# A change to a kernel

A Trainium2 kernel in raw Bass. Each change is traced through the code before it is run; then its result is given, and at the end why.

## The inputs

From the reference program:

~~~python
D_MODEL = 1024
BATCH = 1
SEQ = 512
DEPTH = 2
DEC_BATCH = 1
DEC_SEQ = 256
PAST_LEN = 128
HEAD_DIM = 64
N_ATT_HEADS = 8
N_KV_HEADS = 2
ATT_WIDTH = N_ATT_HEADS * HEAD_DIM
KV_WIDTH = N_KV_HEADS * HEAD_DIM
WINDOW = 128
BLOCK = 128
ROT_DIM = HEAD_DIM // 4
ROPE_THETA = 500000.0
MLSTM_WIDTH = D_MODEL - ATT_WIDTH
N_MLSTM_HEADS = 4
MLSTM_HEAD_DIM = MLSTM_WIDTH // N_MLSTM_HEADS
CHUNK = 128
CONV_WIDTH = 3
MIX_WIDTH = ATT_WIDTH + MLSTM_WIDTH
OFF_AQ = 0
OFF_AK = OFF_AQ + ATT_WIDTH
OFF_AV = OFF_AK + KV_WIDTH
OFF_MQ = OFF_AV + KV_WIDTH
OFF_MK = OFF_MQ + MLSTM_WIDTH
OFF_MV = OFF_MK + MLSTM_WIDTH
OFF_MO = OFF_MV + MLSTM_WIDTH
OFF_G = OFF_MO + MLSTM_WIDTH
N_GATE_COLS = 4 * N_MLSTM_HEADS
IN_WIDTH = OFF_G + N_GATE_COLS
N_MEM = 256
N_X_HEADS = 4
X_HEAD_DIM = D_MODEL // N_X_HEADS
N_EXPERTS = 16
N_GROUPS = 4
EXPERTS_PER_GROUP = N_EXPERTS // N_GROUPS
TOP_K = 2
D_FF_EXPERT = 512
MOE_BLOCK = 128
ALPHA = (2.0 * DEPTH) ** 0.25
BETA = (8.0 * DEPTH) ** -0.25
~~~

The reference program's inputs, by name, type and shape:

~~~text
x_prompt: float32 [1, 512, 1024]
x_sample: float32 [1, 256, 1024]
mem_prompt: float32 [1, 256, 1024]
mem_sample: float32 [1, 256, 1024]
w_in: float32 [2, 1024, 2832]
gate_bias: float32 [2, 16]
conv_w: float32 [2, 3, 1024]
conv_b: float32 [2, 1024]
attn_sink: float32 [2, 8]
attn_norm_g: float32 [2, 512]
mlstm_norm_g: float32 [2, 512]
w_out: float32 [2, 1024, 1024]
ln1_g: float32 [2, 1024]
ln1_b: float32 [2, 1024]
wq_mem: float32 [2, 1024, 1024]
wkv_mem: float32 [2, 1024, 2048]
wo_mem: float32 [2, 1024, 1024]
ln2_g: float32 [2, 1024]
ln2_b: float32 [2, 1024]
router_w: float32 [1024, 16]
router_bias: float32 [16]
w_gate: float32 [2, 16, 1024, 512]
w_up: float32 [2, 16, 1024, 512]
w_down: float32 [2, 16, 512, 1024]
ln3_g: float32 [2, 1024]
ln3_b: float32 [2, 1024]
~~~

## The kernel

This version passes the check below. Parts that the changes do not touch are left out, as marked.

~~~python
from contextlib import ExitStack
from collections import namedtuple
import numpy as np
import concourse.bass as bass
from concourse import mybir
F32 = mybir.dt.float32
F32R = mybir.dt.float32r
I32 = mybir.dt.int32
U32 = mybir.dt.uint32
ALU = mybir.AluOpType
ACT = mybir.ActivationFunctionType
AX = mybir.AxisListType
P = 128
DEPTH = 2
D = 1024
KD = D // P
SEQS = (512, 256)
T = sum(SEQS)
NC = T // P
CHUNKS = tuple(n // P for n in SEQS)
BASE = (0, CHUNKS[0])
# ... lines 22 to 25 left out
GRP = NH // NKV
# ... lines 27 to 33 left out
OFF_K, OFF_MQ, OFF_MK, OFF_MV, OFF_MO, OFF_G = 512, 768, 1280, 1792, 2304, 2816
U_Q, U_MQ, U_MK, U_MV, U_MO = range(0, 10, 2)
NG = 16
NMEM = 256
# ... lines 38 to 40 left out
NE = 16
# ... lines 42 to 44 left out
BLOCKS = (2 * T - NE) // P + NE
XBLOCKS = BLOCKS + 2
EXPERT_ROWS = T
EXPERT_BLOCKS = EXPERT_ROWS // P
ID_COLS = 16
# ... lines 50 to 53 left out
C_ID, C_STRICT, C_ONES, C_MASK = 0, 128, 256, 384
# ... lines 55 to 60 left out
C_STEP = C_FWD + 5
# ... lines 62 to 68 stand in the diff
SW_DIR = 1280
HALF_UNIT = 256
# ... lines 71 to 82 left out
def constants():
# ... lines 84 to 102 left out
    c[:, C_STEP:C_STEP + NC] = P * np.arange(NC)
# ... lines 104 to 110 stand in the diff
          + [(name, c, h) for name in ("v", "o") for h in range(2) for c in range(NC)])
# ... lines 112 to 116 left out
             + [("wo", 0, c) for c in range(2, NC)] + [("wo", q, c) for q in range(1, 4) for c in range(NC)])
# ... lines 118 to 125 stand in the diff
    "x_loaded",
# ... lines 127 to 149 left out
    "yl_ready",
    "yr_ready",
    "y_stored",
# ... lines 153 to 159 stand in the diff
    s = SEQ_OF[c]
    lo, hi = max(c - 1, BASE[s]), min(c + 1, BASE[s] + CHUNKS[s] - 1)
    return lo, hi - lo + 1, (lo - c + 1) * P
def tile_plan(layer, used):
    place, used, turn = {}, list(used), {}
    def add(key, banks):
        b = banks[turn.get(banks, 0) % len(banks)]
        turn[banks] = turn.get(banks, 0) + 1
        place[key] = (b, used[b])
        used[b] += 1
    every = tuple(range(8))
    for name, c in FIRST[layer]:
# ... lines 172 to 177 stand in the diff
        add((k,), every)
# ... lines 179 to 209 left out
    for key in OUT_ORDER:
# ... lines 211 to 216 left out
        for key in keys:
# ... lines 218 to 226 left out
    for i in range(12):
# ... lines 228 to 230 left out
        if i % 4 == 3:
            for m in range(4):
                add(("ox", i // 4, m), (3, 4))
            if i // 4:
                for c in (2 * (i // 4) - 2, 2 * (i // 4) - 1):
# ... lines 236 to 243 stand in the diff
    TILES.append(plan)
    USES_BEFORE_EXPERTS.append(uses)
# ... lines 246 to 256 left out
def build_program(nc, x_prompt, x_sample, memory, w_kvg, w_in, gate_bias, conv_w, conv_b, attn_sink,
# ... lines 258 to 262 left out
    slot_tokens = nc.dram_tensor("slot_tokens", [NE * EXPERT_ROWS, ID_COLS], F32).ap()
    slots_y = nc.dram_tensor("slots_y", [BLOCKS * P, D], F32).ap()
    with ExitStack() as ctx:
        def sb(name, cols, dt=F32):
            return ctx.enter_context(nc.sbuf_tensor(name, [P, cols], dt))
        def sem(name):
            s = ctx.enter_context(nc.semaphore(name))
            return s
        now = [0]
        dve_steps, dve_signals, act_steps, act_signals = [0], {}, [0], {}
        banks = [ctx.enter_context(nc.psum_tensor(f"bank{i}", [P, 512], F32)) for i in range(8)]
        def sb_both(name, cols):
            with nc.sbuf_tensor(name, [P, cols], F32) as plain:
                pass
            return plain, ctx.enter_context(nc.sbuf_tensor(name + "_parts", [P, cols], F32R))
# ... lines 278 to 282 left out
        y_t, y_parts = sb_both("mixed", NC * D)
        y = y_t[:, :].rearrange("p (c d) -> p c d", c=NC)
        mix, mix_parts = sb_both("mixer_region", M_ALL)
        z, z_parts = sb_both("scratch", Z_ALL)
        rrow = sb("running_max_rows", T)
# ... lines 288 to 298 left out
        st = sb("small", 120)
        block_tokens = sb("block_tokens", ID_COLS)
        ident = cst[:, C_ID:C_ID + P]
# ... lines 302 to 356 left out
        lng = z[:, 0:D]
        lnb = z[:, D:2 * D]
        xb = xt_t[:, 0:1024]
# ... lines 360 to 364 left out
        yb = xt_t[:, 3584:4608]
        zero_rows = y[:, NC - 1, ATT:D]
        r_at = [0]
        def rt(n, dt=F32):
            a = y_t[:, r_at[0]:r_at[0] + n]
            r_at[0] += n
            return a if dt == F32 else a.bitcast(dt)
        NS_ = NC * NE
        r_s, r_sel, r_gs, r_m, r_w, r_t1 = rt(NS_), rt(NS_), rt(24), rt(NS_), rt(NS_), rt(NS_)
        r_beat, r_beat2 = rt(256), rt(256)
        r_rank, r_gr, r_sum = rt(NS_), rt(24), rt(NC)
        r_before = rt(2 * NE)
        r_nb, r_end, r_start, r_slot = rt(NE), rt(NE), rt(NE), rt(NS_)
# ... lines 378 to 397 stand in the diff
        router_loaded = sem("router_loaded")
# ... lines 399 to 403 left out
        turned = sem("turned_high_part_ready")
# ... lines 405 to 407 left out
        combined = sem("lower_outputs_combined")
# ... lines 409 to 412 left out
        drained = [sem(f"drained{b}") for b in range(8)]
# ... lines 414 to 435 left out
        ln_var = sem("ln_variance_ready")
        ln_rstd = sem("ln_rstd_ready")
        x_ready = sem("x_ready")
# ... lines 439 to 441 left out
        tokens_loaded = sem("token_numbers_loaded")
        slots_ready = sem("slots_ready")
# ... lines 444 to 449 stand in the diff
# ... lines 450 to 456 left out
        def tile_filled(eng, key):
            b, use = TILES[now[0]][key]
            eng.wait_ge(filled[b], use + 1)
        def tile_drained(eng, key):
            b, use = TILES[now[0]][key]
            eng.wait_ge(drained[b], use + 1)
        def bank_of(key):
            return banks[TILES[now[0]][key][0]]
        def drain_sem(key):
            return drained[TILES[now[0]][key][0]]
# ... lines 467 to 486 left out
        with nc.Block() as block:
            @block.sync
            def _(sp):
                now[0] = 0
                x_src = x_prompt[0].rearrange("(c p) d -> p c d", p=P)
# ... lines 492 to 499 stand in the diff
                load_half(sp, 0, "mk0")
                sp.dma_start(cst[:, P:C_ALL], consts[:, P:C_ALL]).then_inc(consts_loaded, 16)
# ... lines 502 to 504 left out
                for l in range(DEPTH):
                    now[0] = l
                    moe = experts[l]
                    for name, _ in UNITS[SLOTS:]:
                        n = UNIT[name]
                        tile_filled(sp, UNITS[n - SLOTS][1])
                        if name == "wo2":
# ... lines 512 to 514 left out
                            else:
                                kept = x_home.rearrange("(c p) d -> p c d", p=P)
                                x_src = kept[:, 0:2, :], kept[:, 2:4, :], kept[:, 4:6, :]
                            for i in range(3):
                                sp.dma_start(x[:, 2 * i:2 * i + 2, :], x_src[i]).then_inc(x_back, 16)
                        load_half(sp, l, name)
# ... lines 521 to 527 stand in the diff
# ... lines 528 to 541 left out
                    def save_x(c):
                        sp.wait_ge(x_ready, 12 * l + NC + c + 1)
                        sp.dma_start(x_rows[c * P:(c + 1) * P, :], x[:, c, :]).then_inc(x_saved, 16)
# ... lines 545 to 550 stand in the diff
                    load_up(0, 1, moe.ur_loaded)
                    tile_filled(sp, ("wx", NC - 1, 1))
# ... lines 553 to 592 left out
            def _(pool):
                nc.gpsimd.memset(zero_rows, 0.0).then_inc(zeros_made, 1)
                for l in range(DEPTH):
                    now[0] = l
                    moe = experts[l]
                    tile_filled(pool, ("kvg", NC - 1))
# ... lines 599 to 618 left out
                    by_block = slot_tokens.rearrange("(b p) n -> b p n", p=P)
                    def load_tokens(at):
                        row = pool.value_load(r_row[0:1, at], min_val=0, max_val=NE * EXPERT_BLOCKS - 1)
                        nc.gpsimd.dma_start(block_tokens[:, :], by_block[row, :, :]).then_inc(moe.ids_loaded, 16)
                    def gather_block():
                        nc.gpsimd.indirect_dma_start(
# ... lines 625 to 669 stand in the diff
                            pool.wait_ge(ln_scaled, c + 1)
                            nc.gpsimd.tensor_tensor(x[:, c, :], x[:, c, :], lnb, ALU.add).then_inc(x_out, 1)
            @block.scalar
            def _(act):
                for l in range(DEPTH):
# ... lines 675 to 677 left out
                    def step(ins):
                        steps[0] += 1
                        ins.then_inc(act_done, 1)
                        act.wait_ge(act_done, steps[0])
                    signals = act_signals
                    def own(sem_):
                        signals[sem_.name] = signals.get(sem_.name, 0) + 1
                        act.wait_ge(sem_, signals[sem_.name])
# ... lines 686 to 688 left out
                    def drain_copy(key, out, cols, parts=P):
                        tile_filled(act, key)
                        nc.scalar.activation(out, bank_of(key)[0:parts, 0:cols], ACT.Copy).then_inc(drain_sem(key), 1)
                        tile_drained(act, key)
# ... lines 693 to 727 left out
                    if l == 0:
                        for c in range(NC + 2):
                            if c < NC:
                                for h in range(2):
# ... lines 732 to 739 stand in the diff
                        split("mk0")
                        act.wait_ge(consts_loaded, 16)
                    drain_copy(("gi",), rows[:, 0, 0:512], 512, 8)
# ... lines 743 to 990 left out
                    if l < DEPTH - 1:
                        load_rows(l + 1)
# ... lines 993 to 1003 stand in the diff
                                                 ACT.Copy).then_inc(moe.xT_high_ready, 1)
# ... lines 1005 to 1012 stand in the diff
                        act.wait_ge(moe.hTl_filled, b + 1)
                        nc.scalar.activation(hbT[:, 0:2, :], banks[4][:, 0:256].rearrange("p (k t) -> p k t", k=2), ACT.Copy).then_inc(moe.hTl_ready, 1)
                        if not last:
                            act.wait_ge(moe.xT_filled, 2 * b + 4)
# ... lines 1017 to 1022 stand in the diff
                            now[0] = l + 1
                            split("q0")
# ... lines 1025 to 1033 stand in the diff
                            now[0] = l
                        if not last:
                            split_part(1, moe.gb_loaded, b + 2)
                            split_part(2, moe.ul_loaded, b + 2)
# ... lines 1038 to 1046 stand in the diff
                    act.preload_act_table_set("natural_log_exp_and_others")
                    for c in range(NC + 2):
                        if l < DEPTH - 1 and 1 <= c <= NC:
# ... lines 1050 to 1067 left out
            def _(dve):
                for l in range(DEPTH):
# ... lines 1070 to 1072 left out
                    def step(ins):
                        steps[0] += 1
                        ins.then_inc(dve_done, 1)
                        dve.wait_ge(dve_done, steps[0])
                    signals = dve_signals
                    def own(sem_):
                        signals[sem_.name] = signals.get(sem_.name, 0) + 1
                        dve.wait_ge(sem_, signals[sem_.name])
# ... lines 1081 to 1116 left out
                    if l == 0:
                        for c in range(NC + 2):
                            if c < NC:
# ... lines 1120 to 1127 stand in the diff
                                drain_kvg(c - 2)
# ... lines 1129 to 1134 left out
                    tile_drained(dve, ("kvg", NC - 1))
# ... lines 1136 to 1334 left out
                    def ln_stats(i, c):
                        o = 40 + 2 * (i % 2)
                        b = st[:, 70:82]
                        v.bn_stats(b[:, 0:6], x[:, c, 0:512])
                        step(v.bn_stats(b[:, 6:12], x[:, c, 512:D]))
                        v.bn_aggr(st[:, o:o + 2], b).then_inc(ln_var, 1)
                        own(ln_var)
# ... lines 1342 to 1350 stand in the diff
                    def residual_half(c, name, h):
                        key = (name, c, h)
                        tile_filled(dve, key)
                        xh = x[:, c, 512 * h:512 * h + 512]
# ... lines 1355 to 1460 left out
                        tile_drained(dve, ("rl", g))
# ... lines 1462 to 1479 left out
                    def place(g):
# ... lines 1481 to 1491 left out
                        step(v.tensor_reduce(sb_, by_chunk(t1, n), AX.X, ALU.max))
                        v.tensor_copy(slot_ids[:, NC + c0:NC + c0 + n], sb_)
# ... lines 1494 to 1499 stand in the diff
                        raw, lo, hi = expert_part(i)
                        dve.wait_ge(moe.high_ready, halves)
                        v.tensor_tensor(lo, raw, hi.bitcast(F32), ALU.subtract).then_inc(moe.low_ready, 1)
                    def low_block_xT(b):
                        for h in range(2):
                            dve.wait_ge(moe.xT_high_ready, 2 * b + h + 1)
                            ins = v.tensor_tensor(xbT_lo[:, 4 * h:4 * h + 4, :], banks[h][:, :].rearrange("p (k t) -> p k t", k=4),
                                                  xbT_hi[:, 4 * h:4 * h + 4, :].bitcast(F32), ALU.subtract)
                        ins.then_inc(moe.xT_ready, 1)
# ... lines 1509 to 1511 left out
                    residual_ln(NC + 4, 4, "wx")
                    choose(0)
                    residual_half(5, "wx", 0)
# ... lines 1515 to 1525 stand in the diff
                    choose(2)
                    place(2)
# ... lines 1528 to 1542 left out
                    v.tensor_scalar(r_be, r_be, float(NE - 1), None, ALU.min)
                    step(v.tensor_reduce(r_first, cmp2, AX.X, ALU.max))
                    step(v.tensor_tensor(r_first, block, r_first, ALU.subtract))
# ... lines 1546 to 1556 stand in the diff
                    step(v.tensor_tensor(by_chunk(r_slot, NC), by_chunk(r_slot, NC), to_chunks(r_move, NC), ALU.add))
                    step(v.tensor_tensor(r_t1, r_slot, r_m, ALU.mult))
                    step(v.tensor_reduce(sb_, by_chunk(r_t1, NC), AX.X, ALU.max))
# ... lines 1560 to 1569 left out
                    for a, s_ in ((0, sa), (1, sb_)):
# ... lines 1571 to 1581 stand in the diff
                        v.tensor_tensor(hb[:, 0:256], gact[:, 0:256], banks[3][:, 0:256], ALU.mult).then_inc(moe.hl_done, 1)
                        dve.wait_ge(moe.u_filled, b + 2)
                        v.tensor_tensor(hb[:, 256:512], gact[:, 256:512], banks[7][:, 0:256], ALU.mult).then_inc(moe.h_done, 1)
# ... lines 1585 to 1588 left out
                        else:
                            now[0] = l + 1
# ... lines 1591 to 1602 stand in the diff
                            dve.wait_ge(moe.y_filled, 2 * b + 3)
                            v.tensor_copy(yb[:, 512:D], banks[6][:, :]).then_inc(moe.yr_ready, 1)
                            low_part(2, 4 * b + 7)
                            low_part(3, 4 * b + 8)
# ... lines 1607 to 1619 stand in the diff
                    def gain(c):
                        xc, o = x[:, c, :], 40 + 2 * (c % 2)
                        return v.scalar_tensor_tensor(out=xc, in0=xc, scalar=st[:, o:o + 1], in1=lng,
                                                      op0=ALU.subtract, op1=ALU.mult)
                    def shift(c):
                        xc, o = x[:, c, :], 40 + 2 * (c % 2)
# ... lines 1626 to 1633 left out
                    if l < DEPTH - 1:
                        for c in range(NC):
                            combine(c)
                            if c:
# ... lines 1638 to 1643 stand in the diff
# ... lines 1644 to 1657 left out
            def _(pe):
                for l in range(DEPTH):
                    now[0] = l
                    moe = experts[l]
                    def take(key):
                        b, use = TILES[now[0]][key]
                        if use:
                            pe.wait_ge(drained[b], use)
                        return banks[b]
                    def done(ins, key):
# ... lines 1668 to 1673 stand in the diff
# ... lines 1674 to 1700 left out
                            tile_drained(pe, ("xn", c, 0))
                            tile_drained(pe, ("xn", c, 1))
# ... lines 1703 to 1715 left out
# ... lines 1716 to 1721 stand in the diff
                        pe.wait_ge(consts_loaded, 16)
                    tile_drained(pe, ("kvg", NC - 1))
# ... lines 1724 to 1842 left out
                            tile_drained(pe, ("st", gg, n - 1))
# ... lines 1844 to 1967 left out
                    for key in ROUTER_ORDER:
                        if key[0] == "wx":
# ... lines 1970 to 1977 stand in the diff
                            for c in range(c0, c0 + n):
                                for h in range(2):
                                    tile_drained(pe, ("x3", c, h))
# ... lines 1981 to 1984 left out
                        else:
# ... lines 1986 to 1999 left out
                            if g == 2:
                                out = ps[:, NE:2 * NE]
# ... lines 2002 to 2025 stand in the diff
# ... lines 2026 to 2041 left out
                        for k in range(2):
# ... lines 2043 to 2050 stand in the diff
                        ins.then_inc(moe.hT_filled, 1)
                        pe.wait_ge(moe.yl_ready, b + 1)
# ... lines 2053 to 2061 left out
                            ins.then_inc(moe.y_filled, 1)
# ... lines 2063 to 2068 stand in the diff
                sp.wait_ge(out_stored, 16 * NC)
# ... lines 2070 to 2079 left out
    kvg = np.concatenate([w_in[..., OFF_K:OFF_MQ], w_in[..., OFF_G:]], axis=-1)
# ... lines 2081 to 2106 left out
~~~

## The check

Each version is built for the chip and then run in the instruction-level simulator with its race detector on. The run must end, and the outputs must be finite and agree with the reference within bounds. A version can fail by a data race, a semaphore race, a deadlock, NaN or inf, wrong values, a read of memory that it has not written, or a refusal by the build. The simulator fills memory that was never written with NaN and refuses most reads of bytes that still belong to an earlier tile.

## Change 1, to the kernel above

~~~diff
--- before.py
+++ after.py
@@ -62,7 +62,8 @@
 C_IOTA = C_STEP + NC
 C_BASE = C_IOTA + XBLOCKS
 C_ALL = C_BASE + NE
-C_ROWS = C_ALL + NC * ID_COLS
+C_PICK = C_ALL + NC * ID_COLS
+C_ROWS = C_PICK + P
 M_QT, M_KT, M_KV, M_CONV = 0, 3072, 3840, 5376
 M_V = M_CONV + 8 * T
 M_ALL = M_V + NC * MH * (MD + 1)
@@ -104,7 +105,8 @@
     c[:, C_IOTA:C_IOTA + XBLOCKS] = np.arange(XBLOCKS)
     c[:, C_BASE:C_BASE + NE] = EXPERT_ROWS * np.arange(NE)
     tokens = (p[:, None] + P * np.arange(NC)[None, :]).astype(np.int32)
-    c[:, C_ALL:] = np.repeat(tokens, ID_COLS, axis=1).view(np.float32)
+    c[:, C_PICK:] = p
+    c[:, C_ALL:C_PICK] = np.repeat(tokens, ID_COLS, axis=1).view(np.float32)
     return c
 GROUP_ORDER = [(c, n) for c in range(NC) for n in range(NKV)]
 STREAM = ([("cv", 4 + j, s) for j in range(4) for s in range(2)] + [("cv", j, s) for j in range(4) for s in range(2)]
@@ -118,8 +120,8 @@
 QUARTERS = [[("km", 2 * q), ("km", 2 * q + 1)] for q in range(4)] + [[("vm", q, 0), ("vm", q, 1)] for q in range(4)]
 ROUTER_PARTS = ((0, 4), (4, 1), (5, 1))
 ROUTER_ORDER = ([("wx", 4, 0), ("wx", 4, 1)] + [("x3", c, h) for c in range(4) for h in range(2)] + [("rl", 0), ("wx", 5, 0),
-                ("x3", 4, 0), ("x3", 4, 1), ("rl", 1), ("rk", 0), ("wx", 5, 1), ("rk", 1), ("x3", 5, 0), ("x3", 5, 1),
-                ("rl", 2), ("rk", 2)])
+                ("x3", 4, 0), ("x3", 4, 1), ("rl", 1), ("rk", 0), ("wx", 5, 1), ("rk", 1), ("b0", (0, 1, 2)), ("x3", 5, 0), ("x3", 5, 1),
+                ("rl", 2), ("b0", (3, 4)), ("rk", 2), ("b0", (5,))])
 ExpertSems = namedtuple("ExpertSems", [
     "ids_loaded",
     "gather_turn",
@@ -153,7 +155,11 @@
     "all_stored"])
 FIRST = ([("xn", 0), ("xn", 1), ("kvg", 0), ("kvg", 1), ("xn", 2), ("q", 0), ("q", 1), ("xn", 3)]
          + [e for c in range(2, NC) for e in ([("kvg", c), ("q", c)] + ([("xn", c + 2)] if c + 2 < NC else []))],
-         [e for c in range(NC + 1) for e in ([("xn", c)] if c < NC else []) + ([("kvg", c - 1), ("q", c - 1)] if c else [])])
+         [("sp", c) for c in range(3)]
+         + [e for c in range(NC + 1) for e in ([("xn", c)] if c < NC else []) + ([("kvg", c - 1), ("q", c - 1)] if c else [])
+            + ([("sp", c + 2)] if 1 <= c <= 3 else [])])
+SPREAD_BANKS = ((0, 1), (2, 3), (6, 7), (2, 3), (6, 7), (2, 3))
+LAST_SPREAD_BANKS = ((0, 1), (2, 3), (4, 7), (5, 6), (0, 1), (2, 3))
 def slot_tiles(i):
     return STREAM[STARTS[i]:STARTS[i + 1]] if 0 <= i < 12 else []
 def keys_of(c):
@@ -172,6 +178,9 @@
         if name == "xn":
             for h in range(2):
                 add(("xn", c, h), every)
+        elif name == "sp":
+            for h in range(2):
+                add(("sp", c, h), (SPREAD_BANKS[c][h],))
         else:
             add((name, c), every)
     for k in ("gi", "gf", "gs", "kt0", "kt1"):
@@ -236,8 +245,17 @@
                     for h in range(2):
                         add(("wx", c, h), (5, 6, 7))
     for key in ROUTER_ORDER:
+        if key[0] == "b0":
+            if key[1][0] == 0:
+                add(("b0", 0), (5,))
+                add(("b0", 1), (6,))
+            continue
         add(key, {"wx": (5, 6, 7), "x3": (0, 1, 2), "rl": (4,), "rk": (3,)}[key[0]])
-    return place, used
+    uses = list(used)
+    for c in range(NC):
+        for h in range(2):
+            add(("sq", c, h), (LAST_SPREAD_BANKS[c][h],))
+    return place, uses
 TILES, USES_BEFORE_EXPERTS = [], []
 for layer in range(DEPTH):
     plan, uses = tile_plan(layer, USES_BEFORE_EXPERTS[-1] if layer else [0] * 8)
@@ -378,20 +396,25 @@
         r_cmp, r_cmp2 = rt(XBLOCKS * NE), rt(XBLOCKS * NE)
         r_be, r_bei, r_first, r_row = rt(XBLOCKS), rt(XBLOCKS, I32), rt(XBLOCKS), rt(XBLOCKS, I32)
         r_nbi = rt(1, I32)
-        r_lasti = rt(1, I32)
+        r_first_slot, r_last_slot, r_gw_stored = rt(1), rt(NC), rt(NC)
         r_slots = rt(2 * NC)
         slot_ids = rt(2 * NC, I32)
         r_move = rt(NE)
         gw = y_t[:, NC * D - ATT:NC * D - ATT + 2 * NC]
         y_ids = y_t[:, NC * D - ATT + 2 * NC:NC * D - ATT + 4 * NC].bitcast(I32)
         tokens = rrow[:, 0:NC * ID_COLS].rearrange("p (c n) -> p c n", c=NC)
-        early = [mix[:, 12800:13824], z[:, 2048:3072]] + [y_t[:, 2560 + i * D:2560 + i * D + D] for i in range(3)]
-        def late(c):
-            at = c * D
-            at += 0 if at < M_KT else M_CONV - M_KT
-            return mix[:, at:at + D]
-        gathered_early = [sem(f"lower_outputs_gathered{c}") for c in range(NC)]
-        gathered = [sem(f"upper_outputs_gathered{c}") for c in range(NC)]
+        early = [mix[:, 12800:13824], z[:, 2048:3072], y_t[:, 3584:4608], y_t[:, 4608:5632], xb]
+        spread_rows = [y_t[:, 2560 + c * P:2560 + c * P + P] for c in range(NC)]
+        last_yb = mix[:, M_CONV:M_CONV + D]
+        spread_t = mix[:, M_CONV + D:M_CONV + D + NC * P]
+        spread = [spread_t[:, c * P:c * P + P] for c in range(NC)]
+        pick = [y_t[:, 2560 + c * P:2560 + c * P + P] for c in range(NC)]
+        first_x = y_t[:, 3584:4608]
+        slot_numbers = y_t[:, 3328:3456]
+        gathered = [sem(f"outputs_gathered{i}") for i in range(len(early))]
+        def gathers_into(layer, i):
+            n = len(early)
+            return 16 * (layer * len(range(i % n, 2 * NC, n)) + i // n + 1)
         ident_loaded = sem("identity_loaded")
         consts_loaded = sem("constants_loaded")
         x_in = [sem(f"x_loaded{i}") for i in range(4)]
@@ -444,6 +467,12 @@
         ids_ready = sem("block_experts_ready")
         y_ids_ready = sem("output_slots_ready")
         x_scaled = sem("x_scaled")
+        spread_made = sem("spread_rows_made")
+        spread_turned = sem("spread_rows_turned")
+        spread_ready = sem("spread_ready")
+        numbers_loaded = sem("slot_numbers_loaded")
+        picks_ready = sem("first_block_picks_ready")
+        x_left_ready = sem("last_chunk_left_half_ready")
         scattered = sem("slots_scattered")
         x_saved = sem("x_rows_saved")
         mem_hi = sem("memory_high_part_ready")
@@ -492,8 +521,8 @@
                 sp.dma_start(cst[:, 0:P], consts[:, 0:P]).then_inc(ident_loaded, 16)
                 sp.dma_start(x[:, 0, :], x_src[:, 0, :]).then_inc(x_in[0], 16)
                 sp.dma_start(kvg_raw, by_k(w_kvg[0])).then_inc(kvg_loaded, 16)
+                sp.dma_start(x[:, 1, :], x_src[:, 1, :]).then_inc(x_in[1], 16)
                 load_half(sp, 0, "q0")
-                sp.dma_start(x[:, 1, :], x_src[:, 1, :]).then_inc(x_in[1], 16)
                 load_half(sp, 0, "q1")
                 sp.dma_start(x[:, 2:4, :], x_src[:, 2:4, :]).then_inc(x_in[2], 16)
                 sp.dma_start(x[:, 4:6, :], x_sample[0].rearrange("(c p) d -> p c d", p=P)).then_inc(x_in[3], 16)
@@ -521,7 +550,7 @@
                         if name == "wo2":
                             tile_filled(sp, ("nm", 7, 1))
                             sp.dma_start(mem_raw, by_k(memory)).then_inc(mem_loaded, 16)
-                            sp.dma_start(rrow[:, 0:NC * ID_COLS], consts[:, C_ALL:C_ROWS]).then_inc(tokens_loaded, 16)
+                            sp.dma_start(rrow[:, 0:NC * ID_COLS], consts[:, C_ALL:C_PICK]).then_inc(tokens_loaded, 16)
                         if name == "mk1" and l == 0:
                             sp.wait_ge(zeros_made, 1)
                             each = NE * EXPERT_ROWS * ID_COLS // (P * 512)
@@ -545,6 +574,7 @@
                     for c in range(NC - 1):
                         save_x(c)
                     tile_filled(sp, ("wx", NC - 1, 0))
+                    sp.dma_start(slot_numbers, consts[:, C_PICK:C_ROWS]).then_inc(numbers_loaded, 16)
                     load_gate(0, 0, moe.ga_loaded)
                     load_gate(0, 1, moe.gb_loaded)
                     load_up(0, 0, moe.ul_loaded)
@@ -625,45 +655,39 @@
                             xb, None, x_rows[:, :],
                             bass.IndirectOffsetOnAxis(ap=block_tokens[:, 0:1].bitcast(U32), axis=0)).then_inc(moe.x_loaded, 16)
                     pool.wait_ge(scattered, 192 * l + 16 * 2 * NC)
-                    nc.gpsimd.dma_start(block_tokens[:, :], by_block[0, :, :]).then_inc(moe.ids_loaded, 16)
-                    pool.wait_ge(x_saved, 96 * l + 16 * NC)
-                    pool.wait_ge(moe.ids_loaded, 16)
-                    gather_block()
-                    pool.wait_ge(moe.x_loaded, 16)
                     pool.wait_ge(ids_ready, 1 * l + 1)
                     n_blocks = pool.value_load(r_nbi[0:1, 0:1], min_val=NE, max_val=BLOCKS)
                     load_tokens(slice(1, 2))
+                    pool.wait_ge(x_saved, 96 * l + 16 * NC)
                     def next_block(b, at):
-                        pool.wait_ge(moe.xT_filled, 2 * b + 2)
-                        pool.wait_ge(moe.ids_loaded, 16 * b + 32)
+                        pool.wait_ge(moe.ids_loaded, 16 * b + 16)
                         pool.sem_inc(moe.gather_turn, 1)
                         gather_block()
-                        pool.wait_ge(moe.x_loaded, 16 * b + 32)
+                        pool.wait_ge(moe.x_loaded, 16 * b + 16)
                         pool.sem_inc(moe.gather_turn, 1)
                         load_tokens(at)
                     for c in range(NC):
+                        if c:
+                            pool.wait_ge(moe.xT_filled, 2 * c + 2)
                         next_block(c, slice(c + 2, c + 3))
+                        if c == 0:
+                            pool.wait_ge(moe.xT_filled, 2)
                         nc.gpsimd.tensor_scalar(x[:, c, :], x[:, c, :], ALPHA, None, ALU.mult).then_inc(x_scaled, 1)
                     with pool.Fori(NC, n_blocks - 1) as b:
+                        pool.wait_ge(moe.xT_filled, 2 * b + 2)
                         next_block(b, bass.ds(b + 2, 1))
                     def gather_outputs(out, a, c, signal):
                         nc.gpsimd.indirect_dma_start(
                             out, None, slots_y[:, :],
                             bass.IndirectOffsetOnAxis(ap=y_ids[:, a * NC + c:a * NC + c + 1].bitcast(U32), axis=0)).then_inc(signal, 16)
-                    last_start = pool.value_load(r_lasti[0:1, 0:1], min_val=NE - 1, max_val=BLOCKS - 1)
                     pool.wait_ge(y_ids_ready, 1 * l + 1)
-                    pool.wait_ge(moe.y_stored, 32 * last_start + 32)
+                    pool.wait_ge(moe.y_stored, 32 * n_blocks)
                     pool.sem_inc(moe.all_stored, 1)
                     pool.wait_ge(moe.all_stored, 1)
-                    for c in range(NC):
-                        if c >= len(early):
-                            pool.wait_ge(combined, 6 * l + c - len(early) + 1)
-                        gather_outputs(early[c % len(early)], 0, c, gathered_early[c])
-                    pool.wait_ge(moe.y_stored, 32 * n_blocks + 32)
-                    pool.sem_inc(moe.all_stored, 1)
-                    pool.wait_ge(moe.all_stored, 2)
-                    for c in range(NC):
-                        gather_outputs(late(c), 1, c, gathered[c])
+                    for i in range(2 * NC):
+                        if i >= len(early):
+                            pool.wait_ge(combined, 12 * l + i - len(early) + 1)
+                        gather_outputs(early[i % len(early)], i % 2, i // 2, gathered[i % len(early)])
                     if l == DEPTH - 1:
                         pool.wait_ge(ln_rows_loaded[2], 32 * l + 32)
                         for c in range(NC - 1):
@@ -732,8 +756,8 @@
                                     high_x(("xn", c, h), c, h)
                             if c == 0:
                                 split("kvg")
+                            if c == 1:
                                 split("q0")
-                            if c == 1:
                                 split("q1")
                             if c >= 2:
                                 drain_q(c - 2)
@@ -993,11 +1017,8 @@
                         now[0] = l + 1
                         split("kvg")
                         now[0] = l
-                    act.wait_ge(ids_ready, 1 * l + 1)
-                    n_blocks = act.value_load(r_nbi[0:1, 0:1], min_val=NE, max_val=BLOCKS)
-                    act.sem_inc(moe.g_ready, 1)
-                    act.sem_inc(moe.yl_ready, 1)
-                    act.sem_inc(moe.y_stored, 32)
+                    for h in range(2):
+                        drain_copy(("b0", h), first_x[:, 512 * h:512 * h + 512], 512)
                     def block_xT():
                         for h in range(2):
                             nc.scalar.activation(xbT_hi[:, 4 * h:4 * h + 4, :], banks[h][:, :].rearrange("p (k t) -> p k t", k=4),
@@ -1005,8 +1026,14 @@
                             own(moe.xT_high_ready)
                     act.wait_ge(moe.xT_filled, 2)
                     block_xT()
+                    act.wait_ge(ids_ready, 1 * l + 1)
+                    n_blocks = act.value_load(r_nbi[0:1, 0:1], min_val=NE, max_val=BLOCKS)
+                    act.sem_inc(moe.g_ready, 1)
+                    act.sem_inc(moe.yl_ready, 1)
+                    act.sem_inc(moe.y_stored, 32)
                     by_block = slots_y.rearrange("(b p) d -> b p d", p=P)
                     def expert_block(b, last):
+                        y_at = last_yb if last else yb
                         act.wait_ge(moe.h_done, b + 1)
                         act.wait_ge(moe.g_filled, b + 2)
                         nc.scalar.activation(gact, banks[2][:, :], ACT.Silu).then_inc(moe.g_ready, 1)
@@ -1017,6 +1044,10 @@
                             block_xT()
                         act.wait_ge(moe.hT_filled, b + 1)
                         nc.scalar.activation(hbT[:, 2:4, :], banks[3][:, 256:512].rearrange("p (k t) -> p k t", k=2), ACT.Copy).then_inc(moe.hT_ready, 1)
+                        if last:
+                            act.wait_ge(spread_turned, 2 * l + 2)
+                            nc.scalar.activation(spread_t[:, 0:512], banks[0][:, :], ACT.Copy)
+                            nc.scalar.activation(spread_t[:, 512:768], banks[1][:, 0:256], ACT.Copy).then_inc(spread_ready, 1)
                         if not last:
                             split_part(0, moe.ga_loaded, b + 2)
                         elif l < DEPTH - 1:
@@ -1025,9 +1056,10 @@
                             now[0] = l
                         act.wait_ge(moe.y_stored, 32 * b + 32)
                         act.wait_ge(moe.y_filled, 2 * b + 2)
-                        nc.scalar.activation(yb[:, 0:512], banks[5][:, :], ACT.Copy).then_inc(moe.yl_ready, 1)
-                        act.wait_ge(moe.yl_ready, b + 2)
-                        act.dma_start(by_block[b, :, 0:512], yb[:, 0:512]).then_inc(moe.y_stored, 16)
+                        nc.scalar.activation(y_at[:, 0:512], banks[5][:, :], ACT.Copy).then_inc(moe.yl_ready, 1)
+                        if not last:
+                            act.wait_ge(moe.yl_ready, b + 2)
+                            act.dma_start(by_block[b, :, 0:512], yb[:, 0:512]).then_inc(moe.y_stored, 16)
                         if last and l < DEPTH - 1:
                             now[0] = l + 1
                             split("q1")
@@ -1038,9 +1070,10 @@
                             split_part(3, moe.ur_loaded, b + 2)
                         else:
                             act.wait_ge(moe.y_filled, 2 * b + 3)
-                            nc.scalar.activation(yb[:, 512:D], banks[6][:, :], ACT.Copy).then_inc(moe.yr_ready, 1)
-                        act.wait_ge(moe.yr_ready, b + 2)
-                        act.dma_start(by_block[b, :, 512:D], yb[:, 512:D]).then_inc(moe.y_stored, 16)
+                            nc.scalar.activation(y_at[:, 512:D], banks[6][:, :], ACT.Copy).then_inc(moe.yr_ready, 1)
+                        if not last:
+                            act.wait_ge(moe.yr_ready, b + 2)
+                            act.dma_start(by_block[b, :, 512:D], yb[:, 512:D]).then_inc(moe.y_stored, 16)
                     with act.Fori(0, n_blocks - 1) as b:
                         expert_block(b, False)
                     expert_block(n_blocks - 1, True)
@@ -1120,8 +1153,8 @@
                                 low_x(c)
                             if c == 0:
                                 low_weights("kvg")
+                            if c == 1:
                                 low_weights("q0")
-                            if c == 1:
                                 low_weights("q1")
                                 dve.wait_ge(rows_loaded, 4 * 16)
                             if c >= 2:
@@ -1342,9 +1375,9 @@
                     def ln_apply(i, c):
                         o = 40 + 2 * (i % 2)
                         dve.wait_ge(ln_rows_loaded[i // NC], 32 * l + 32)
-                        dve.wait_ge(ln_rstd, 18 * l + i + 1)
                         step(v.scalar_tensor_tensor(out=x[:, c, :], in0=x[:, c, :], scalar=st[:, o:o + 1], in1=lng,
                                                     op0=ALU.subtract, op1=ALU.mult))
+                        dve.wait_ge(ln_rstd, 18 * l + i + 1)
                         v.scalar_tensor_tensor(out=x[:, c, :], in0=x[:, c, :], scalar=st[:, o + 1:o + 2], in1=lnb,
                                                op0=ALU.mult, op1=ALU.add).then_inc(x_ready, 1)
                         own(x_ready)
@@ -1494,6 +1527,10 @@
                         step(v.scalar_tensor_tensor(out=t1, in0=slot, scalar=FAR, in1=m_, op0=ALU.subtract, op1=ALU.mult))
                         step(v.tensor_reduce(sa, by_chunk(t1, n), AX.X, ALU.min))
                         step(v.tensor_scalar(sa, sa, FAR, None, ALU.add))
+                        dve.wait_ge(numbers_loaded, 16 * l + 16)
+                        for c in range(c0, c0 + n):
+                            v.tensor_scalar(pick[c], slot_numbers, r_slots[:, c:c + 1], None,
+                                            ALU.is_equal).then_inc(picks_ready, 1)
                         v.tensor_copy(slot_ids[:, c0:c0 + n], sa).then_inc(slots_ready, 1)
                         own(slots_ready)
                     def low_part(i, halves):
@@ -1515,11 +1552,23 @@
                     choose(1)
                     place(0)
                     low_part(0, 1)
+                    stats = st[:, 70:82]
+                    v.bn_stats(stats[:, 0:6], x[:, 5, 0:512])
                     residual_half(5, "wx", 1)
                     tile_drained(dve, ("wx", 5, 0))
                     tile_drained(dve, ("wx", 5, 1))
-                    ln_stats(NC + 5, 5)
-                    ln_apply(NC + 5, 5)
+                    step(v.bn_stats(stats[:, 6:12], x[:, 5, 512:D]))
+                    v.bn_aggr(st[:, 42:44], stats).then_inc(ln_var, 1)
+                    own(ln_var)
+                    for h in range(2):
+                        xh, w = x[:, 5, 512 * h:512 * h + 512], slice(512 * h, 512 * h + 512)
+                        step(v.scalar_tensor_tensor(out=xh, in0=xh, scalar=st[:, 42:43], in1=lng[:, w], op0=ALU.subtract, op1=ALU.mult))
+                        if h == 0:
+                            dve.wait_ge(ln_rstd, 18 * l + NC + 6)
+                        v.scalar_tensor_tensor(out=xh, in0=xh, scalar=st[:, 43:44], in1=lnb[:, w], op0=ALU.mult,
+                                               op1=ALU.add).then_inc((x_left_ready, x_ready)[h], 1)
+                    own(x_left_ready)
+                    own(x_ready)
                     place(1)
                     low_part(1, 2)
                     low_part(2, 3)
@@ -1546,11 +1595,10 @@
                     step(v.tensor_scalar(r_first, r_first, float(EXPERT_BLOCKS - 1), None, ALU.min))
                     v.tensor_copy(r_bei, r_be)
                     v.scalar_tensor_tensor(out=r_row, in0=r_be, scalar=float(EXPERT_BLOCKS), in1=r_first, op0=ALU.mult, op1=ALU.add)
-                    v.tensor_copy(r_lasti, r_start[:, NE - 1:NE])
                     v.tensor_copy(r_nbi, r_end[:, NE - 1:NE]).then_inc(ids_ready, 1)
                     own(ids_ready)
+                    low_block_xT(0)
                     low_part(3, 4)
-                    low_block_xT(0)
                     sa, sb_ = r_slots[:, 0:NC], r_slots[:, NC:2 * NC]
                     step(v.scalar_tensor_tensor(out=r_move, in0=r_start, scalar=float(P), in1=cst[:, C_BASE:C_BASE + NE],
                                                 op0=ALU.mult, op1=ALU.subtract))
@@ -1571,11 +1619,25 @@
                         step(v.tensor_tensor(by_chunk(r_t1, NC), by_chunk(r_slot, NC), s_.unsqueeze(2).broadcast_to([P, NC, NE]), ALU.is_equal))
                         step(v.tensor_tensor(r_t1, r_t1, r_w, ALU.mult))
                         step(v.tensor_reduce(gw[:, a * NC:(a + 1) * NC], by_chunk(r_t1, NC), AX.X, ALU.add))
+                    step(v.tensor_scalar(r_first_slot, r_end[:, NE - 1:NE], -float(P), float(P), ALU.mult, ALU.add))
+                    step(v.tensor_scalar(r_last_slot, sb_, r_first_slot, None, ALU.add))
+                    for c in range(NC):
+                        v.tensor_scalar(spread_rows[c], slot_numbers, r_last_slot[:, c:c + 1], gw[:, NC + c:NC + c + 1],
+                                        ALU.is_equal, ALU.mult).then_inc(spread_made, 1)
+                    step(v.scalar_tensor_tensor(out=r_gw_stored, in0=r_last_slot, scalar=0.0, in1=gw[:, NC:2 * NC],
+                                                op0=ALU.is_lt, op1=ALU.mult))
                     n_blocks = dve.value_load(r_nbi[0:1, 0:1], min_val=NE, max_val=BLOCKS)
                     if l < DEPTH - 1:
                         now[0] = l + 1
                         low_weights("kvg")
                         now[0] = l
+                    def add_stored(c):
+                        for a, w in ((0, gw[:, c:c + 1]), (1, r_gw_stored[:, c:c + 1])):
+                            i = 2 * c + a
+                            dve.wait_ge(gathered[i % len(early)], gathers_into(l, i))
+                            v.scalar_tensor_tensor(out=x[:, c, :], in0=early[i % len(early)], scalar=w, in1=x[:, c, :],
+                                                   op0=ALU.mult, op1=ALU.add).then_inc(combined, 1)
+                            dve.wait_ge(combined, 12 * l + i + 1)
                     def expert_block(b, last):
                         dve.wait_ge(moe.g_ready, b + 2)
                         dve.wait_ge(moe.ul_filled, b + 1)
@@ -1591,12 +1653,10 @@
                             if l < DEPTH - 1:
                                 low_weights("q0")
                             dve.wait_ge(x_scaled, 6 * l + 6)
-                            for c in range(NC):
-                                if c == NC - 1 and l < DEPTH - 1:
+                            for c in range(NC - 1 + l):
+                                if c == NC - 2 and l < DEPTH - 1:
                                     low_weights("q1")
-                                dve.wait_ge(gathered_early[c], 16 * l + 16)
-                                v.scalar_tensor_tensor(out=x[:, c, :], in0=early[c % len(early)], scalar=gw[:, c:c + 1],
-                                                       in1=x[:, c, :], op0=ALU.mult, op1=ALU.add).then_inc(combined, 1)
+                                add_stored(c)
                             now[0] = l
                         if not last:
                             dve.wait_ge(moe.y_stored, 32 * b + 32)
@@ -1607,13 +1667,17 @@
                     with dve.Fori(0, n_blocks - 1) as b:
                         expert_block(b, False)
                     expert_block(n_blocks - 1, True)
-                    dve.wait_ge(combined, 6 * l + 6)
                     dve.wait_ge(ln_rows_loaded[2], 32 * l + 32)
                     def combine(c):
-                        xc = x[:, c, :]
-                        dve.wait_ge(gathered[c], l * 16 + 16)
-                        step(v.scalar_tensor_tensor(out=xc, in0=late(c), scalar=gw[:, NC + c:NC + c + 1],
-                                                    in1=xc, op0=ALU.mult, op1=ALU.add))
+                        now[0] = min(l + 1, DEPTH - 1)
+                        for h in range(2):
+                            key = ("sp" if l < DEPTH - 1 else "sq", c, h)
+                            xh = x[:, c, 512 * h:512 * h + 512]
+                            tile_filled(dve, key)
+                            v.tensor_tensor(xh, xh, bank_of(key)[:, :], ALU.add).then_inc(drain_sem(key), 1)
+                        for h in range(2):
+                            tile_drained(dve, ("sp" if l < DEPTH - 1 else "sq", c, h))
+                        now[0] = l
                         if l == DEPTH - 1 and c >= 2:
                             dve.wait_ge(ln_scaled, c - 1)
                         ln_stats(2 * NC + c, c)
@@ -1638,6 +1702,8 @@
                                 next_low_x(c - 1)
                             step(gain(c))
                             shift(c)
+                            if c == 1:
+                                add_stored(NC - 1)
                             if c >= 2:
                                 now[0] = l + 1
                                 dve.wait_ge(rows_loaded, 64 * l + 128)
@@ -1668,6 +1734,11 @@
                         ins.then_inc(filled[TILES[now[0]][key][0]], 1)
                     def unit_ready(name):
                         pe.wait_ge(w_lo, len(SPLITS) * l + SPLITS[name] + 1)
+                    def spread_last(name, c):
+                        pe.wait_ge(spread_ready, l + (name == "sq"))
+                        for h in range(2):
+                            ps = take((name, c, h))
+                            done(pe.matmul(ps[:, :], spread[c], last_yb[:, 512 * h:512 * h + 512], start=True, stop=True), (name, c, h))
                     def three(ps, lhs, rhs, ks=KD):
                         for k in range(ks):
                             for a, (i, j) in enumerate(((0, 0), (0, 1), (1, 0))):
@@ -1716,6 +1787,8 @@
                     for step_, c in FIRST[l]:
                         if step_ == "xn":
                             turn_x(c)
+                        elif step_ == "sp":
+                            spread_last("sp", c)
                         else:
                             first_products(c, step_)
                     if l == 0:
@@ -1970,8 +2043,21 @@
                             cross_half(key[1], key[2])
                         elif key[0] == "x3":
                             _, c, h = key
-                            pe.wait_ge(x_ready, 12 * l + NC + c + 1)
+                            if key == ("x3", 5, 0):
+                                pe.wait_ge(x_left_ready, l + 1)
+                            else:
+                                pe.wait_ge(x_ready, 12 * l + NC + c + 1)
                             turn4(key, lambda k: x[:, c, (4 * h + k) * P:(4 * h + k + 1) * P])
+                        elif key[0] == "b0":
+                            if key[1][0] == 0:
+                                first_ps = take(("b0", 0)), take(("b0", 1))
+                            for c in key[1]:
+                                pe.wait_ge(picks_ready, 6 * l + c + 1)
+                                for h in range(2):
+                                    ins = pe.matmul(first_ps[h][:, :], pick[c], x[:, c, 512 * h:512 * h + 512],
+                                                    start=c == 0, stop=c == NC - 1)
+                                    if c == NC - 1:
+                                        done(ins, ("b0", h))
                         elif key[0] == "rl":
                             c0, n = ROUTER_PARTS[key[1]]
                             ps = take(key)
@@ -2002,24 +2088,32 @@
                                 pe.matmul(out, ones, before, start=True, stop=False)
                                 ins = pe.matmul(out, ones, mask(NC - 1), start=False, stop=True)
                             done(ins, key)
+                    for bk in range(8):
+                        if bk not in (5, 6):
+                            pe.wait_ge(drained[bk], USES_BEFORE_EXPERTS[l][bk])
+                    def turn_block(source):
+                        for h in range(2):
+                            if source is first_x:
+                                tile_drained(pe, ("b0", h))
+                            for k in range(4):
+                                q = 4 * h + k
+                                ins = pe.transpose(banks[h][:, k * P:(k + 1) * P], source[:, q * P:(q + 1) * P], ident)
+                            ins.then_inc(moe.xT_filled, 1)
+                    turn_block(first_x)
                     pe.wait_ge(ids_ready, 1 * l + 1)
                     n_blocks = pe.value_load(r_nbi[0:1, 0:1], min_val=NE, max_val=BLOCKS)
                     pe.sem_inc(moe.g_filled, 1)
                     pe.sem_inc(moe.u_filled, 1)
                     pe.sem_inc(moe.y_filled, 1)
-                    for bk in range(8):
-                        pe.wait_ge(drained[bk], USES_BEFORE_EXPERTS[l][bk])
-                    def turn_block():
-                        for h in range(2):
-                            for k in range(4):
-                                q = 4 * h + k
-                                ins = pe.transpose(banks[h][:, k * P:(k + 1) * P], xb[:, q * P:(q + 1) * P], ident)
-                            ins.then_inc(moe.xT_filled, 1)
                     parts = [expert_part(i) for i in range(6)]
-                    pe.wait_ge(moe.x_loaded, 16)
-                    turn_block()
                     def expert_block(b, last):
                         pe.wait_ge(moe.xT_ready, b + 1)
+                        if last:
+                            pe.wait_ge(spread_made, 6 * l + 6)
+                            for c in range(NC):
+                                ins = pe.transpose(banks[c // 4][:, c % 4 * P:c % 4 * P + P], spread_rows[c], ident)
+                                if c in (3, NC - 1):
+                                    ins.then_inc(spread_turned, 1)
                         pe.wait_ge(moe.g_ready, b + 1)
                         for h in range(2):
                             pe.wait_ge(moe.low_ready, 4 * b + 4 + h)
@@ -2043,8 +2137,8 @@
                             ins = pe.transpose(banks[4][:, k * P:(k + 1) * P], hb[:, k * P:(k + 1) * P], ident)
                         ins.then_inc(moe.hTl_filled, 1)
                         if not last:
-                            pe.wait_ge(moe.x_loaded, 16 * b + 32)
-                            turn_block()
+                            pe.wait_ge(moe.x_loaded, 16 * b + 16)
+                            turn_block(xb)
                         pe.wait_ge(moe.h_done, b + 2)
                         for k in range(2, 4):
                             ins = pe.transpose(banks[3][:, k * P:(k + 1) * P], hb[:, k * P:(k + 1) * P], ident)
@@ -2063,6 +2157,11 @@
                     with pe.Fori(0, n_blocks - 1) as b:
                         expert_block(b, False)
                     expert_block(n_blocks - 1, True)
+                    pe.wait_ge(moe.yl_ready, n_blocks + 1)
+                    pe.wait_ge(moe.yr_ready, n_blocks + 1)
+                    if l == DEPTH - 1:
+                        for c in range(NC):
+                            spread_last("sq", c)
         with nc.Block() as end:
             @end.sync
             def _(sp):
~~~

### Trace

1. Hunks in order.
- Constants: `C_PICK` holds 128 columns `c[:, C_PICK:] = p`; token columns become `C_ALL:C_PICK`.
- `ROUTER_ORDER`, `FIRST`, `tile_plan`: `b0` tiles in banks 5 and 6, `sp` tiles in `SPREAD_BANKS`, `sq` tiles in `LAST_SPREAD_BANKS`, not counted in `uses`.
- Buffers: `early` has five slots; `late` goes; `spread_rows`/`pick` at y_t 2560:3328, `slot_numbers` at 3328:3456, `first_x` at 3584:4608, `last_yb` and `spread` in `mix`.
- Semaphores: `gathered[5]`, `spread_made/turned/ready`, `numbers_loaded`, `picks_ready`, `x_left_ready`.
- sync: load order, token slice, `slot_numbers` load.
- Pool: block 0 is no longer gathered; 12 output gathers follow one wait.
- ACT: drains `b0`; the last block goes to `last_yb` and is not stored.
- DVE: LN halves, picks, spread rows, `r_gw_stored`, `add_stored`, `combine` from PSUM.
- PE: `b0` matmuls, `turn_block(first_x)`, spread transposes, `spread_last`.

2. Block 0. Does the pick give the gathered rows? `pick[c]` is `slot_numbers == r_slots[:, c]`, taken before the move, when slot = 768·expert + rank. Slots 0..127 are expert 0, and the minimum slot `sa` always carries expert 0. The matmul contracts over tokens, so out[slot, d] = x[token, d]; padding rows are 0. Banks 5 and 6 hold it, with `start=c == 0` once per bank. `wx` rotates over 5, 6, 7: the twelfth, `wx 5,1`, is in 7 and the eleventh in 6, whose drain `take` awaits. This holds.

3. Does the `b0` placement deadlock? PE waits `picks_ready` 6l+3 after issuing `rk 0` and `wx 5,1`. DVE makes picks 0..3 in `place(0)`, which precedes `residual_half(5, "wx", 1)`. Nothing needed is queued behind the PE wait. Picks 4 and 5 follow `rk 1` and `rk 2` likewise. `x3 5,0` waits `x_left_ready`, and `x3 5,1` waits 12l+12, before `b0 (5,)`. No cycle is visible.

4. `v.bn_stats(stats[:, 0:6], x[:, 5, 0:512])` now stands before `tile_drained(dve, ("wx", 5, 0))`. Is the left half landed? `residual_half(5, "wx", 0)` is issued before `choose(1)` and `place(0)`, and `place(0)` ends with `own(slots_ready)`, a wait on a later DVE instruction. The Trainium skill describes VectorE's queue as strict FIFO, with the next op held until the pipe empties; the later completion covers the earlier write.

5. `pick` and `spread_rows` share bytes. Can DVE overwrite picks before PE reads them? DVE runs `low_block_xT(0)` first, waiting `xT_high_ready`; ACT sets that after `xT_filled` 2; PE sets that after `tile_drained(pe, ("b0", h))`. All picks are read by then. Scratch: the `rt` sizes printed reach about 2416, under 2560.

6. Pool block gathers. `load_tokens(1)` gives ids 16; `next_block(0)` waits 16 and gathers block 1, `x_loaded` 16, matching PE's `16 * b + 16` at b=0. c=1 waits `xT_filled` 4, set by block 1's turn. The Fori over NC..n_blocks-2 ends with block n_blocks-1. Scaling x[:, 0] waits `xT_filled` 2, after the `b0` matmuls; `x_saved` covers the stores. Counts close.

7. `y_stored`: ACT adds 32, then 32 per block for the n_blocks-1 non-last blocks, so it ends at 32·n_blocks. Pool waits exactly that; ACT's wait in the last block at b=n_blocks-1 is 32·n_blocks too. No hang.

8. Gather slots. n=5 and 12 gathers: slots 0 and 1 take 3 per layer, the others 2; `gathers_into` gives 16, 32, 48 for slot 0 at i=0, 5, 10, then 64 at i=0 in layer 1. Reuse waits `combined` 12l+i-4, after the read of i-5. In layer 0 `add_stored(5)` runs at c==1 of the combine loop, before combine(5). Ordered.

9. Spread tiles in layer 1: xn0 takes banks 0,1, xn1 2,3, kvg0 4, q0 5, then sp3 takes 2,3 after xn1 drains; sp4 follows xn2 in 6,7; sp5 follows xn3 in 2,3. Every predecessor needs only earlier chunks. Before `sp` 0, PE waits `yl_ready` and `yr_ready` at n_blocks+1, and `spread_ready`, so the readers of banks 0, 1, 5, 6 are finished. Whether the bytes of `spread_t` and `last_yb` in `mix` are free during the last block rests on lines left out.

10. What do the output gathers read? Every pass reads `slots_y[:, :]` at `y_ids` for a=0 and a=1 of all chunks. `slots_y` is an internal `dram_tensor`; its only printed writers are the two `act.dma_start(by_block[b, ...])`, now under `if not last`. So in layer 0 rows 128·(n_blocks-1) .. 128·n_blocks-1 are written by nothing shown.

11. Does any token index those rows? `r_last_slot = sb_ - 128·(n_blocks-1)`; values at or above 0 are slots in the last block, which is expert 15's last. The whole spread mechanism exists for tokens with such `sb_`. With n_blocks at least 16, expert 15 has its own block, so any token routed there may lie in it; 768 tokens with top 2 of 16 make an empty one unlikely. The diff does not change how `y_ids` is formed, and before the change those ids had to address the last block, because `gather_outputs(late(c), 1, c, ...)` fetched it after `32 * n_blocks + 32`. No clamp or redirect is added. The lines that form `y_ids` are left out.

12. Does the zero weight remove it? `r_gw_stored` is 0 for these tokens, and `add_stored` computes `early * w + x`. Unwritten memory is NaN in the simulator, and NaN · 0 = NaN, so x[token, :] becomes NaN before the PSUM add. Could `slots_y` be zeroed elsewhere? The printed zeroing sizes itself by `NE * EXPERT_ROWS * ID_COLS`, which is `slot_tokens`; no printed line clears `slots_y`. In layer 1 the same rows may hold older finite data, yet layer 0 already poisons x.

13. Legality: `is_equal, mult` with two [P,1] fp32 pointer scalars, both in SBUF, shares one dtype. `combine` has one PSUM input. Matmul outputs are 512 fp32, one bank. These close.

14. Weighing: semaphore counts, bank reuse and picks close. The first fault expected is in layer 0's `add_stored`: the gather fetches last-block rows of `slots_y` that are no longer stored, and 0 times NaN stays NaN. The forecast is NaN, with doubt only over an unseen clear of `slots_y` or how DRAM is filled.

Verdict before the run: it produces NaN or inf (chance of passing: 30 in 100).

### Result

The version passed the check.

## Why change 1 passed

A near version failed with a data race:

~~~text
RaceCondition: Single-core race (core 0)
READ(x_transposed) without proper synchronization with prior op WRITE(x_transposed_parts) which is Activation instruction #747, but this READ is only synchronized with Activation instructions through #746.
Prior Instruction I-2782 : ACT Activation wait:S[filled3]>=51 out=[dt.float32r@x_transposed_parts_set+3200:[[6144, 128], [768, 4], [1, 128]]] in=[dt.float32@bank3_set:[[512, 128], [1, 512]], 0, 1, 0] func=ActivationFunctionType.Copy  update:S[turned_high_part_ready]++1
[cut]
~~~

From that version to this one (the hunks that bear on the fault; 2 others are left out):

~~~diff
--- before.py
+++ after.py
@@ -407,5 +406,7 @@
         early = [mix[:, 12800:13824], z[:, 2048:3072], y_t[:, 3584:4608], y_t[:, 4608:5632], xb]
         spread_rows = [y_t[:, 2560 + c * P:2560 + c * P + P] for c in range(NC)]
-        spread = [cmp_at[:, c * P:c * P + P] for c in range(NC)]
+        last_yb = mix[:, M_CONV:M_CONV + D]
+        spread_t = mix[:, M_CONV + D:M_CONV + D + NC * P]
+        spread = [spread_t[:, c * P:c * P + P] for c in range(NC)]
         pick = [y_t[:, 2560 + c * P:2560 + c * P + P] for c in range(NC)]
         first_x = y_t[:, 3584:4608]
@@ -1033,8 +1034,5 @@
                     by_block = slots_y.rearrange("(b p) d -> b p d", p=P)
                     def expert_block(b, last):
-                        if last:
-                            act.wait_ge(spread_turned, 2 * l + 2)
-                            nc.scalar.activation(cmp_at[:, 0:512], banks[0][:, :], ACT.Copy)
-                            nc.scalar.activation(cmp_at[:, 512:768], banks[1][:, 0:256], ACT.Copy).then_inc(spread_ready, 1)
+                        y_at = last_yb if last else yb
                         act.wait_ge(moe.h_done, b + 1)
                         act.wait_ge(moe.g_filled, b + 2)
@@ -1055,5 +1057,5 @@
                         act.wait_ge(moe.y_stored, 32 * b + 32)
                         act.wait_ge(moe.y_filled, 2 * b + 2)
-                        nc.scalar.activation(yb[:, 0:512], banks[5][:, :], ACT.Copy).then_inc(moe.yl_ready, 1)
+                        nc.scalar.activation(y_at[:, 0:512], banks[5][:, :], ACT.Copy).then_inc(moe.yl_ready, 1)
                         if not last:
                             act.wait_ge(moe.yl_ready, b + 2)
@@ -1069,5 +1071,5 @@
                         else:
                             act.wait_ge(moe.y_filled, 2 * b + 3)
-                            nc.scalar.activation(yb[:, 512:D], banks[6][:, :], ACT.Copy).then_inc(moe.yr_ready, 1)
+                            nc.scalar.activation(y_at[:, 512:D], banks[6][:, :], ACT.Copy).then_inc(moe.yr_ready, 1)
                         if not last:
                             act.wait_ge(moe.yr_ready, b + 2)
@@ -1737,5 +1739,5 @@
                         for h in range(2):
                             ps = take((name, c, h))
-                            done(pe.matmul(ps[:, :], spread[c], yb[:, 512 * h:512 * h + 512], start=True, stop=True), (name, c, h))
+                            done(pe.matmul(ps[:, :], spread[c], last_yb[:, 512 * h:512 * h + 512], start=True, stop=True), (name, c, h))
                     def three(ps, lhs, rhs, ks=KD):
                         for k in range(ks):
~~~

In layer 1's first phase, `FIRST` puts `("sp", 3)` to `("sp", 5)` after `("xn", 1)`, so the last expert block's output must stay intact while the ACT copies of the `xn` tiles already refill x_transposed. `last_yb = mix[:, M_CONV:M_CONV + D]` keeps it out of that buffer. It spans mix columns 5376 to 6399, `spread_t` 6400 to 7167, and `early[0]` begins at 12800, so these three are disjoint.

The near version left the output in `yb = xt_t[:, 3584:4608]`. The named ACT write starts at 3200 with four runs of 128, 768 apart; its second run, 3968 to 4095, lies inside `yb`. It takes bank 3, where the trace's placement puts `("xn", 1, 1)`. The cut message does not name the reader, but the only read of x_transposed that the shown hunks take away is the one of `yb` in `spread_last`. Likely it is the left half of `("sp", 3)`, whose `take` of bank 2 waits for the drain of `("xn", 1, 0)` and not for this ACT copy.

The right half of chunk 0 would already have covered 3840 to 3967, so a wait alone would still have left the matmul's source overwritten (not run). The deciding rule comes from code and message: bytes read by late `sp` matmuls must not be reused by the `xn` copies between them. In the passing start kernel the last block was stored and gathered from `slots_y`, so no such late read of `yb` existed.

The trace in hindsight. Step 12 carried the wrong forecast, which step 14 and the verdict repeat: "so x[token, :] becomes NaN". Steps 10 and 11 stand as far as the print goes: no printed line writes those rows in layer 0, and the gathers do fetch by `y_ids`. That the fetched bytes are NaN was assumed from the fill rule for memory, with no printed line fixing the contents of `slots_y`. The pass refutes NaN reaching an output; why is not shown. On a chip, zero times leftover DRAM contents remains unsettled (not run).

Step 9 ordered the `sp` and `xn` tiles by bank only. It never asked which bytes the `xn` copies overwrite between the `sp` matmuls. The definition of `yb` in `xt_t`, the new `last_yb` and the `FIRST` order showed that risk.

Step 4 claims each next op is held until the pipe empties. The Trainium skill says an op that is not held starts earlier, and that the drain does not make a read after write safe. The later instructions and `own(slots_ready)` in `place(0)` are the better support.

To carry over. When a result stays on chip to be consumed later instead of being stored, list every write to its bytes up to the last consumer, next layer's included. Bank and semaphore counts alone do not show such an overlap.
